# A change to a kernel

A Trainium2 kernel in raw Bass. Each change is traced through the code before it is run; then its result is given, and at the end why.

## The inputs

From the reference program:

~~~python
D_MODEL = 1024
BATCH = 1
SEQ = 512
DEPTH = 1
DEC_BATCH = 8
DEC_SEQ = 8
PAST_LEN = 4096
PAGE_SIZE = 128
H_M = 4
DH_M = D_MODEL // (2 * H_M)
W_M = H_M * DH_M
H_F = 8
DH_F = D_MODEL // (2 * H_F)
W_F = H_F * DH_F
D_MIX = W_M + W_F
N_IN = 4 * W_M + 2 * H_M + 3 * W_F + H_F
D_FF = -(-8 * D_MODEL // (3 * 256)) * 256
CHUNK = 128
Q_BLOCK = 128
FOX_F_BIAS = 4.0
EPS = 1e-6
kernel_name = 'hymba_mlstm_fox_decode_step'
_drawn_inputs = setup_inputs
def setup_inputs(seed: int = 0) -> dict:
    key = jax.random.key(seed)
    ks = jax.random.split(key, 24)
    n_pages = PAST_LEN // PAGE_SIZE
    n_pool = (DEC_BATCH * n_pages * 5) // 4
    nrm = lambda kk, shape, s=1.0: s * jax.random.normal(kk, shape, jnp.float32)
    return {
        'x_prompt': nrm(ks[0], (BATCH, SEQ, D_MODEL)),
        'x_sample': nrm(ks[1], (DEC_BATCH, DEC_SEQ, D_MODEL)),
        'cache_fox_k': nrm(ks[2], (DEPTH, n_pool, PAGE_SIZE, H_F, DH_F)),
        'cache_fox_v': nrm(ks[3], (DEPTH, n_pool, PAGE_SIZE, H_F, DH_F)),
        'cache_fox_logf': jax.nn.log_sigmoid(nrm(ks[4], (DEPTH, n_pool, PAGE_SIZE, H_F)) + FOX_F_BIAS),
        'page_table': jax.random.permutation(ks[5], n_pool)[: DEC_BATCH * n_pages].reshape(DEC_BATCH, n_pages).astype(jnp.int32),
        'state_mlstm_C': nrm(ks[6], (DEPTH, DEC_BATCH, H_M, DH_M, DH_M), 0.5),
        'state_mlstm_n': nrm(ks[7], (DEPTH, DEC_BATCH, H_M, DH_M), 0.5),
        'state_mlstm_m': nrm(ks[8], (DEPTH, DEC_BATCH, H_M)),
        'norm_mix_g': 1.0 + nrm(ks[9], (DEPTH, D_MODEL), 0.01),
        'w_in': nrm(ks[10], (DEPTH, D_MODEL, N_IN), D_MODEL ** -0.5),
        'b_m_igate': nrm(ks[11], (DEPTH, H_M), 0.1),
        'b_m_fgate': jnp.linspace(3.0, 6.0, H_M)[None, :] + nrm(ks[12], (DEPTH, H_M), 0.1),
        'b_f_fgate': FOX_F_BIAS + nrm(ks[13], (DEPTH, H_F), 0.1),
        'mlstm_head_g': 1.0 + nrm(ks[14], (DEPTH, W_M), 0.01),
        'w_out': nrm(ks[15], (DEPTH, D_MIX, D_MODEL), D_MIX ** -0.5),
        'norm_ffn_g': 1.0 + nrm(ks[16], (DEPTH, D_MODEL), 0.01),
        'w_gate': nrm(ks[17], (DEPTH, D_MODEL, D_FF), D_MODEL ** -0.5),
        'w_up': nrm(ks[18], (DEPTH, D_MODEL, D_FF), D_MODEL ** -0.5),
        'w_down': nrm(ks[19], (DEPTH, D_FF, D_MODEL), D_FF ** -0.5),
        'norm_final_g': 1.0 + nrm(ks[20], (D_MODEL,), 0.01),
    }
def setup_inputs(seed=0):
    import zlib
    import numpy as np
    out = dict(_drawn_inputs(seed))
    spreads = {}
    factors = {'cache_fox_logf': 3.644,
     'norm_mix_g': 2.931,
     'mlstm_head_g': 8.0,
     'norm_ffn_g': 8.0,
     'norm_final_g': 5.872}
    for name, (base, spread) in spreads.items():
        noise = np.random.default_rng([zlib.crc32(name.encode()), seed]).standard_normal(out[name].shape)
        drawn = base * np.exp(spread * noise) if base else spread * noise
        out[name] = jnp.asarray(drawn.astype(out[name].dtype))
    for name, factor in factors.items():
        out[name] = (out[name] * factor).astype(out[name].dtype)
    return out
~~~

## The kernel

This version passes the check below. Parts that the changes do not touch are left out, as marked.

~~~python
from contextlib import ExitStack
import numpy as np
import concourse.bass as bass
from concourse import mybir
F32 = mybir.dt.float32
F32R = mybir.dt.float32r
I32 = mybir.dt.int32
ALU = mybir.AluOpType
ACT = mybir.ActivationFunctionType
AX = mybir.AxisListType
P = 128
D = 1024
KT = D // P
SEQ, DB, DS = 512, 8, 8
NS = DB * DS
T = SEQ + NS
TH = T // 2
ST = SEQ // P
HM, DM = 4, 128
HF, DF = 8, 64
NJ = HF // 2
# ... lines 22 to 27 left out
PAST = PAGES * PAGE
EPS = 1e-6
NEG = -1e30
ROWS_F, ROWS_FF = 32, 64
GR = ROWS_FF + HF
QM, KM, VM, OM, QF, KF, VF = 0, 4, 8, 12, 16, 20, 24
NT_IN = 28
# ... lines 35 to 47 left out
def constants():
    s, t = np.arange(P)[:, None], np.arange(P)[None, :]
    causal_t = np.where(s <= t, 0.0, NEG)
    causal_n = np.where(t <= s, 0.0, NEG)
    s6, t6 = np.arange(NS)[:, None], np.arange(NS)[None, :]
    causal_s = np.full((P, NS), NEG)
    causal_s[:NS] = np.where((s6 <= t6) & (s6 // DS == t6 // DS), 0.0, NEG)
    block = np.zeros((P, DB))
    block[:NS] = s6 // DS == np.arange(DB)[None, :]
    new_mask = np.full((P, DB, NS), NEG)
    for b in range(DB):
        for q in range(DS):
            for h in range(HF):
# ... lines 61 to 68 stand in the diff
    sel8[np.arange(HF), np.arange(HF)] = 1.0
    selq = np.repeat(np.eye(HF), DS, axis=1)
    reset = np.ones(T)
    reset[0] = 0.0
    reset[SEQ::DS] = 0.0
    rows = np.zeros((HF, HM * P + HF * P + NS + 2 * T))
    rows[:HM, :HM * P] = sel4.reshape(HM, -1)
    rows[:, HM * P:HM * P + HF * P] = sel8.reshape(HF, -1)
    rows[:, HM * P + HF * P:HM * P + HF * P + NS] = selq
# ... lines 78 to 84 stand in the diff
    with ctx:
        def sb(name, shape, dt=F32):
            return ctx.enter_context(nc.sbuf_tensor(name, shape, dt))
        def sem(name):
            return ctx.enter_context(nc.semaphore(name))
        PS = ctx.enter_context(nc.psum_tensor("PS", [P, 8, 512], F32))
        wide = sb("wide", [P, WIDE_COLS])
        rowc = sb("rowc", [HF, ROW_COLS])
        gains = sb("gains", [P, 3 * KT + HM])
        epsc = sb("epsc", [P, 1])
        o = 0
        ident = wide[:, o:o + P]; o += P
        causal_t = wide[:, o:o + P]; o += P
        causal_n = wide[:, o:o + P]; o += P
        causal_s = wide[:, o:o + NS]; o += NS
        block_of = wide[:, o:o + DB]; o += DB
# ... lines 101 to 107 stand in the diff
        selq = rowc[:, o:o + NS]; o += NS
        keep = rowc[:, o:o + T]; o += T
        drop = rowc[:, o:o + T]
        qbd = sb("qbd", [P, 2, NJ, NS])
        kf_new = sb("kf_new", [P, NJ, NS])
        qf_new = sb("qf_new", [P, NJ, NS])
        vf_new = sb("vf_new", [NS, HF * DF])
        bias_new = sb("bias_new", [NS, DB, NS])
        ptab = sb("ptab", [1, DB * PAGES], I32)
        pidx = sb("pidx", [P, 2], I32)
        pgs = sb("pgs", [P, 2, HF])
        gbias = sb("gbias", [GR, 1])
        wg = sb("wg", [P, KT, GR])
        m_top = sb("m_top", [HM, T])
        emt = sb("emt", [HM, T])
        winter = sb("winter", [HM, NS])
        ca = sb("ca", [ROWS_F + HM, T])
        cat = sb("cat", [P, ST + 1, ROWS_F + HM])
        lff = sb("lff", [HF, T])
        ncf = sb("ncf", [HF, T])
        mst = sb("mst", [HM, DB])
        dec = sb("dec", [HM, DB])
        nml = sb("nml", [HM, 1])
        mout = sb("mout", [HM, 1 + DB])
# ... lines 132 to 138 stand in the diff
        sri = sb("sri", [P, 2])
        osb = sb("osb", [P, HF * DF])
        fmx = sb("fmx", [P, 5, ST])
        base = -(-nc.sbuf_base // 32) * 32
        arena = sb("arena", [P, ARENA])
        assert nc.sbuf_base == base + 4 * ARENA
        at = [0]
        def take(words):
            at[0] += words
            assert at[0] <= ARENA, at[0]
            return arena[:, at[0] - words:at[0]]
# ... lines 150 to 160 left out
        mixT = xT
# ... lines 162 to 166 left out
        PT = take(NT_IN * T).rearrange("p (n t) -> p n t", n=NT_IN)
        at[0] = X_AT
        lg = take(2 * HF * PAGE).rearrange("p (a h k) -> p a h k", a=2, h=HF)
        gu, gd = (take(T)[0:GR] for _ in range(2))
        at[0] = ROWS_AT
        gx, ge = (take(T)[0:GR] for _ in range(2))
        li, lfm, bm, mt, mprev, a0 = (take(T)[0:HM] for _ in range(6))
        at[0] = ACT_AT
        sq = take(2 * T).rearrange("p (a t) -> p a t", a=2)
        rb = take(T)
        at[0] = H_AT
        knat, vnat, fnat = (take((ST + 1) * 512).rearrange("p (i c) -> p i c", i=ST + 1) for _ in range(3))
        at[0] = W_AT
        ctm = take(HM * DB * DM).rearrange("p (h b v) -> p h b v", h=HM, b=DB)
# ... lines 181 to 196 stand in the diff
        ncm = take(512).rearrange("p (i s) -> p i s", i=ST)
        pts = take(2 * 512).rearrange("p (i s) -> p i s", i=2)
        at[0] = H_AT
        scp = take(ST * 512).rearrange("p (i s) -> p i s", i=ST)
        pp = take(ST * 512).rearrange("p (i s) -> p i s", i=ST)
        assert at[0] <= H_AT + 2 * (ST + 1) * 512
        at[0] = H_AT
        kring = [take(PC * NJ * P).rearrange("p (g j k) -> p g j k", g=PC, j=NJ) for _ in range(4)]
# ... lines 205 to 215 left out
        bias = [take(PAST) for _ in range(2)]
        at[0] = W_AT
        w_raw = [take(WSLOT) for _ in range(2)]
# ... lines 219 to 223 left out
        stage = take(2 * T).rearrange("p (a t) -> p a t", a=2)
        bscr = nc.dram_tensor("bias_scratch", [DB, HF, PAST], F32, kind="Internal").ap()
        names = """const_in x_in0 x_in1 x_in2 x_in3 x_again small_in state_in idx_in lg_in w_in0 w_in1
            k_in0 k_in1 k_in2 k_in3 k_first0 k_first1 k_first2 k_first3
            v_last0 v_last1 v_last2 v_last3 v_in0 v_in1 v_in2 v_in3 bias_in0 bias_in1 bias_out out_dma zeroed
            sq_ready sq_used root_done rinv_done h_ready
# ... lines 230 to 237 stand in the diff
            y_ready y_out passed""".split()
        S = {n: sem(n) for n in names}
        x_in = [S[f"x_in{i}"] for i in range(4)]
        w_in = [S["w_in0"], S["w_in1"]]
        k_in = [S[f"k_in{i}"] for i in range(4)]
        v_in = [S[f"v_in{i}"] for i in range(4)]
# ... lines 244 to 246 left out
        def pair(b):
            return PS[:, b:b + 2, 0:TH]
        def halves(ap):
            return ap.rearrange("p (a t) -> p a t", a=2)
# ... lines 251 to 267 left out
        def _(sp):
            for i in range(4):
                sp.dma_start(xT[:, 2 * i:2 * i + 2, :], A["x"][:, 2 * i:2 * i + 2, :]).then_inc(x_in[i], 16)
            sp.dma_start(wide[:, :], A["wide"]).then_inc(S["const_in"], 16)
            sp.dma_start(rowc[:, :], A["rows"]).then_inc(S["const_in"], 16)
            sp.dma_start(gains[:, :], A["gains"]).then_inc(S["const_in"], 16)
            sp.dma_start(wg[:, :, :], A["wgate"]).then_inc(S["small_in"], 16)
            sp.dma_start(gbias[:, :], A["gbias"]).then_inc(S["small_in"], 16)
            sp.dma_start(ptab[:, :], A["ptab"]).then_inc(S["small_in"], 16)
            sp.dma_start(mst[:, :], A["m"]).then_inc(S["small_in"], 16)
            sp.dma_start(nst[:, :, :], A["n"]).then_inc(S["small_in"], 16)
# ... lines 279 to 294 left out
            sp.dma_start(ctm[:, :, :, :], A["C"]).then_inc(S["state_in"], 16)
# ... lines 296 to 301 left out
            def load_bias(b, par, wait):
                if wait:
                    sp.wait_ge(S["sc_evac"], (b - 1) * CH)
                for h in range(HF):
                    src = bass.AP(bscr.tensor, b * (HF * PAST) + h * PAST, [[0, DS], [1, PAST]])
                    sp.dma_start(bias[par][h * DS:(h + 1) * DS, :], src).then_inc(bias_in[par], 16)
            sp.wait_ge(S["small_in"], 5 * 16)
            sp.wait_ge(S["bias_out"], 8 * 16)
# ... lines 310 to 312 left out
            sp.wait_ge(S["out_dma"], 16 * OUT_EARLY)
# ... lines 314 to 333 left out
            def x_again():
                sp.wait_ge(S["mixed"], KT)
                sp.dma_start(xT[:, :, :], A["x"]).then_inc(S["x_again"], 16)
# ... lines 337 to 342 left out
            for kt in range(KT):
                sp.wait_ge(S["y_ready"], kt + 1)
                sp.dma_start(A["o_y"][:, kt, :], y[:, kt, :]).then_inc(S["y_out"], 16)
            sp.wait_ge(S["y_out"], KT * 16)
        @blk.gpsimd
        def _(pool):
            nc.gpsimd.memset(epsc[:, :], EPS).then_inc(S["zeroed"], 1)
            nc.gpsimd.memset(ca[:, :], 0.0).then_inc(S["zeroed"], 1)
            nc.gpsimd.memset(qbd[:, :, :, :], 0.0).then_inc(S["zeroed"], 1)
            pool.dma_start(pidx[:, :], A["pidx"]).then_inc(S["idx_in"], 16)
# ... lines 353 to 365 left out
            for half in range(2):
                nc.gpsimd.indirect_dma_start(
                    lg[:, half, :, :].rearrange("p h k -> p (h k)"), None, A["logf"],
                    bass.IndirectOffsetOnAxis(ap=pidx[:, half:half + 1], axis=0)).then_inc(S["lg_in"], 16)
            split_lows(NT_IN, w_raw_in, w_hi_in, w_lo_in, WT, 0, first=1)
            pool.wait_ge(S["page_done"], 1)
            for b in range(DB):
                pool.dma_start(bscr[b].rearrange("h (g k) -> g h k", g=PAGES),
                               lg[(b % 4) * PAGES:(b % 4 + 1) * PAGES, b // 4, :, :]).then_inc(S["bias_out"], 16)
            pool.wait_ge(S["rows_ready"], 1)
            pool.dma_start(A["o_logf"], lff[:, :]).then_inc(S["out_dma"], 16)
            pool.dma_start(A["o_m"], mout[:, :]).then_inc(S["out_dma"], 16)
            pool.wait_ge(S["tile_evac"], NT_IN)
            pool.dma_start(A["o_kf"], PT[:, KF:KF + NJ, :]).then_inc(S["out_dma"], 16)
            pool.dma_start(A["o_vf"], PT[:, VF:VF + NJ, :]).then_inc(S["out_dma"], 16)
# ... lines 381 to 387 stand in the diff
                if not (isinstance(b, int) and b < 2):
                    pool.wait_ge(S["sc_done"], (b - 1) * CH)
                for p2 in range(2):
                    rows = slice(p2 * DF, p2 * DF + DF)
                    dst = stepped(qbd[rows, par, :, :], p2 * DS, [[NS + 2 * DS, NJ], [1, DS]])
                    nc.gpsimd.tensor_copy(dst, qf_new[rows, :, bass.ds(b * DS, DS)]).then_inc(S["q_ready"], 1)
# ... lines 394 to 398 left out
            pool.wait_ge(S["out_dma"], 16 * OUT_EARLY)
# ... lines 400 to 426 left out
        def _(act):
# ... lines 428 to 434 left out
            def split_high(u, s, raw, hi, words, first=False):
# ... lines 436 to 439 left out
                a.copy(hi[s][:, 0:words], raw[s][:, 0:words]).then_inc(S["wh_ready"], 1)
            def normalised(n):
                for kt in range(KT):
                    act.wait_ge(S["nh_ready"], n * KT + kt + 1)
                    a.copy(h_hi[:, kt, :], sq[:, kt % 2, :]).then_inc(S["nhi_ready"], 1)
# ... lines 445 to 451 left out
            def projected(i, ahead):
                for t in range(4):
# ... lines 454 to 458 left out
                    a.copy(dst, pair(2 * t)).then_inc(S["tile_evac"], 1)
# ... lines 460 to 465 left out
            a.activation(winter[:, :], mprev[:, SEQ:T], ACT.Exp)
            a.activation(dec[:, :], dec[:, :], ACT.Exp)
            a.activation(ca[0:HM, 0:SEQ], a0[:, 0:SEQ], ACT.Exp, bias=nml[:, 0:1])
            a.activation(ca[0:HM, SEQ:T], a0[:, SEQ:T], ACT.Exp).then_inc(S["rows_act"], 1)
            act.wait_ge(S["rows_act"], 1)
            for n in range(1, 3 * (ST + 1), 2):
                rows = P if n % (ST + 1) < ST else NS
                dst = (knat, vnat, fnat)[n // (ST + 1)]
                act.wait_ge(S["nat_done"], n + 1)
                a.copy(dst[0:rows, n % (ST + 1), :], PS[0:rows, n % 4, :]).then_inc(S["nat_out_s"], 1)
            a.activation(PT[:, OM:OM + HM, :], PT[:, OM:OM + HM, :], ACT.Sigmoid).then_inc(S["sig_ready"], 1)
            act.wait_ge(S["cat_evac"], 2)
# ... lines 478 to 491 stand in the diff
                    act.wait_ge(S["mg_ready"], n + 1)
                    if n >= 2:
                        act.wait_ge(S["mst_ready"], n - 1)
                    ab = cat[0:rows, i, ROWS_F + h:ROWS_F + h + 1]
                    e = a.activation(me[0:rows, n % 2, 0:w], gm[0:rows, n % 2, 0:w], ACT.Exp, bias=ab)
# ... lines 497 to 511 stand in the diff
                    act.wait_ge(S["f_max"], ST * h)
                a.copy(ncb, PS[:, 0, :]).then_inc(S["fb_evac"], 1)
            for h in range(HF):
                if h == 0:
                    fox_biases(0)
                for i in range(ST):
# ... lines 518 to 521 left out
                    a.activation(pp[:, i, 0:w], scp[:, i, 0:w], ACT.Exp, bias=fmx[:, 2, i:i + 1],
# ... lines 523 to 525 left out
                for j in range(ST):
# ... lines 527 to 530 left out
                    a.copy(pts[:, j % 2, j * P:SEQ], PS[:, 5 + j % 2, j * P:SEQ]).then_inc(S["ft_evac"], 1)
                act.wait_ge(S["fo_done"], (h + 1) * ST)
                rows = slice((h % 2) * DF, (h % 2) * DF + DF)
                a.copy(mixT[rows, NJ + h // 2, 0:SEQ], PS[0:DF, 7, :]).then_inc(S["fo_evac"], 1)
            act.wait_ge(S["fo_done"], HF * ST)
            act.wait_ge(S["out_dma"], 16 * OUT_EARLY)
            act.wait_ge(S["new_copied"], 3)
            a.copy(vn_hi[0:NS, :], vf_new[:, :]).then_inc(S["vh_ready"], 1)
            def sample(b):
                first = isinstance(b, int) and b == 0
                for c in range(CH + 1):
                    if c < CH:
# ... lines 543 to 549 left out
                        a.activation(probs[0:NS, c % 3, 0:n], scores[0:NS, c * 512:c * 512 + n], ACT.Exp,
                                     bias=snm[:, 1:2], accum_out=ssum[:, c:c + 1]).then_inc(S["p_ready"], 1)
# ... lines 552 to 579 left out
            for kt in range(KT):
                a.copy(h_hi[:, kt, :], mixT[:, kt, :]).then_inc(S["nhi_ready"], 1)
# ... lines 582 to 591 left out
            for r, n in enumerate(ROUNDS):
                def hidden(i, ahead, u0=u0, f0=f0):
                    for t in range(2):
# ... lines 595 to 600 left out
                        a.activation(halves(stage[:, t, :]), pair(4 * t), ACT.Silu).then_inc(S["silu_done"], 1)
# ... lines 602 to 616 left out
        def _(dve):
            v = nc.vector
            def square(kt, u, t):
# ... lines 620 to 622 left out
                v.tensor_tensor(stage[:, t, :], x_tile, x_tile, ALU.mult).then_inc(S["sq_ready"], 1)
            def norm(n, highs):
                dve.wait_ge(S["root_done"], n + 1)
                v.reciprocal(rb, rb).then_inc(S["rinv_done"], 1)
                dve.wait_ge(S["rinv_done"], n + 1)
                def scaled(kt, out, done):
                    v.scalar_tensor_tensor(out=out, in0=xT[:, kt, :],
                                           scalar=gains[:, n * KT + kt:n * KT + kt + 1],
                                           in1=rb, op0=ALU.mult, op1=ALU.mult).then_inc(S[done], 1)
# ... lines 632 to 699 left out
            v.tensor_scalar(ncf[:, :], ncf[:, :], -1.0, None, ALU.mult).then_inc(S["rows_ready"], 1)
            dve.wait_ge(S["lg_in"], 32)
            for half in range(2):
                for h in range(HF):
                    last = v.tensor_tensor_scan(lg[:, half, h, :], ones, lg[:, half, h, :], 0.0, ALU.mult, ALU.add)
            last.then_inc(S["page_step"], 1)
# ... lines 706 to 708 left out
            for half in range(2):
                last = v.scalar_tensor_tensor(
# ... lines 711 to 713 left out
            last.then_inc(S["page_done"], 1)
# ... lines 715 to 720 left out
            v.tensor_copy(qf_new[:, :, :], PT[:, QF:QF + NJ, SEQ:T]).then_inc(S["new_copied"], 1)
            v.tensor_copy(kf_new[:, :, :], PT[:, KF:KF + NJ, SEQ:T]).then_inc(S["new_copied"], 1)
# ... lines 723 to 731 left out
            v.tensor_copy(cat[0:NS, ST, :], PS[0:NS, 4, ST * R:(ST + 1) * R]).then_inc(S["cat_evac"], 1)
# ... lines 733 to 741 left out
            dve.wait_ge(S["bias_out"], 8 * 16)
            dve.wait_ge(S["out_dma"], 16 * 4)
            mdv = [0]
            def mstep(ins):
                mdv[0] += 1
                ins.then_inc(S["mdv"], 1)
                dve.wait_ge(S["mdv"], mdv[0])
            def weigh(h, i):
                n = h * (ST + 1) + i
                rows, w = (P, SEQ - i * P) if i < ST else (NS, NS)
                dve.wait_ge(S["me_ready"], n + 1)
                dve.wait_ge(S["ms_done"], n + 1)
                if n >= 2:
# ... lines 755 to 774 stand in the diff
                    if n >= 2:
                        dve.wait_ge(S["me_ready"], n - 1)
                    v.tensor_tensor(gm[0:rows, n % 2, 0:w], nmb[0:rows, i * P:i * P + w],
                                    causal_t if i < ST else causal_s[0:NS, :], ALU.add)\
                        .then_inc(S["mg_ready"], 1)
# ... lines 780 to 811 stand in the diff
                ins.then_inc(S["f_dve"], 1)
                dve.wait_ge(S["f_dve"], fd[0])
            for h in range(HF):
                dve.wait_ge(S["fb_evac"], h + 1)
                fstep(v.tensor_tensor(ncm[:, :, :], ncb.rearrange("p (i s) -> p i s", i=ST),
                                      causal_n.unsqueeze(1).broadcast_to([P, ST, P]), ALU.add))
# ... lines 818 to 830 left out
                for i in range(ST):
                    dve.wait_ge(S["f_exp"], h * ST + i + 1)
                    fstep(v.reciprocal(fmx[:, 4, i:i + 1], fmx[:, 3, i:i + 1]))
                    v.tensor_scalar(pp[:, i, 0:(i + 1) * P], pp[:, i, 0:(i + 1) * P], fmx[:, 4, i:i + 1], None,
                                    ALU.mult).then_inc(S["f_pn"], 1)
# ... lines 836 to 839 left out
            dve.wait_ge(S["out_dma"], 16 * OUT_EARLY)
# ... lines 841 to 843 left out
            def score(b, par, c):
# ... lines 845 to 856 left out
                else:
                    nb = bias_new[:, bass.ds(b, 1), :].rearrange("p a k -> p (a k)")
                    v.tensor_tensor(chunk, PS[0:NS, c % 3, 0:n], nb, ALU.add).then_inc(S["sc_evac"], 1)
# ... lines 860 to 872 left out
            def sample(b, par, qk, pv, ot):
# ... lines 874 to 887 left out
                if qk:
# ... lines 889 to 894 left out
                    v.tensor_scalar(snm[:, 1:2], snm[:, 0:1], -1.0, None, ALU.mult).then_inc(S["mx_ready"], 1)
                if pv:
                    low_probs(b - 1, NCH)
                    dve.wait_ge(S["p_ready"], b * CH)
                    v.tensor_reduce(sri[0:NS, 0:1], ssum[:, :], AX.X, ALU.add).then_inc(S["sum_read"], 1)
                    dve.wait_ge(S["sum_read"], b * 1)
                    v.reciprocal(sri[0:NS, 1:2], sri[0:NS, 0:1])
                    v.reciprocal(sri[NS:2 * NS, 1:2], sri[0:NS, 0:1]).then_inc(S["sum_ready"], 1)
# ... lines 903 to 920 left out
            def residual(u0, evacuated, squares=None):
                with dve.Fori(0, KT // 2) as i:
                    for t in range(2):
                        dve.wait_ge(S["unit_done"], i * 2 + (u0 + t + 1))
                        dst = xT[:, bass.ds(i * 2 + t, 1), :].rearrange("p a (g t) -> p (a g) t", g=2)
                        v.tensor_tensor(dst, pair(2 * t), dst, ALU.add).then_inc(S["tile_evac"], 1)
# ... lines 927 to 952 left out
        def _(pe):
            mm = nc.tensor.matmul
            def ssq(n, kt, t):
                pe.wait_ge(S["sq_ready"], kt + (n * KT + 1))
                for g in range(2):
                    last = mm(PS[:, 4 + g, 0:TH], ones, stage[:, t, g * TH:(g + 1) * TH],
                              start=(isinstance(kt, int) and kt == 0), stop=(isinstance(kt, int) and kt == KT - 1))
                last.then_inc(S["sq_used"], 1)
            def product_step(bk, hi, lo, x_hi, x_lo, kt, kts):
                for n, (w, x) in enumerate(((hi, x_hi), (hi, x_lo), (lo, x_hi))):
                    for g in range(2):
                        last = mm(PS[:, bk + g, 0:TH], w(kt), x[:, kt, g * TH:(g + 1) * TH],
                                  start=(kt == 0 and n == 0), stop=(kt == kts - 1 and n == 2))
                return last
            def product(bk, hi, lo, x_hi, x_lo, kts):
                for kt in range(kts):
                    last = product_step(bk, hi, lo, x_hi, x_lo, kt, kts)
# ... lines 970 to 977 left out
            for kt in range(KT + 2):
                if kt < KT:
                    pe.wait_ge(S["nh_ready"], kt + 1)
                    for g in range(2):
                        last = mm(PS[0:GR, 6 + g, 0:TH], wg[:, kt, :], sq[:, kt % 2, g * TH:(g + 1) * TH],
                                  start=(kt == 0), stop=(kt == KT - 1))
                    last.then_inc(S["wg_used"], 1)
                if kt >= 2:
# ... lines 986 to 988 left out
                    for t in range(2):
                        last = product_step(2 * t, weight_tile(w_hi_in, t, 0, KT), weight_tile(w_lo_in, t, 0, KT),
                                            h_hi, h_lo, kt - 2, KT)
                        if kt - 2 == KT - 1:
                            last.then_inc(S["unit_done"], 1)
# ... lines 994 to 1011 left out
            for n in range(3 * (ST + 1)):
# ... lines 1013 to 1016 left out
                for c in range(4):
                    last = nc.tensor.transpose(PS[0:w, n % 4, c * P:(c + 1) * P], PT[:, t0 + c, i * P:i * P + w],
                                               ident)
                last.then_inc(S["nat_done"], 1)
# ... lines 1021 to 1025 left out
                nc.tensor.transpose(PS[0:w, 4, i * R:(i + 1) * R], ca[:, i * P:i * P + w], ident[0:R, 0:R])
            pe.wait_ge(S["page_done"], 1)
            for h in range(HM):
                mm(PS[:, 5, 32 + h * DB:32 + (h + 1) * DB], sel4[:, h * P:(h + 1) * P], dec[:, :],
                   start=True, stop=True)
            mm(PS[0:NS, 5, 64:64 + NS], selq, ncf[:, SEQ:T], start=True, stop=True).then_inc(S["cat_done"], 1)
            pe.wait_ge(S["cat_evac"], 2)
# ... lines 1033 to 1098 stand in the diff
                    pe.wait_ge(S["fb_evac"], h)
                mm(PS[:, 0, :], sel8[:, h * P:(h + 1) * P], ncf[:, 0:SEQ], start=True, stop=True)\
                    .then_inc(S["fb_done"], 1)
                for i in range(ST):
                    if h:
                        pe.wait_ge(S["f_max"], (h - 1) * ST + i + 1)
                    mm(PS[:, 1 + i, 0:(i + 1) * P], PT[rows, QF + h // 2, i * P:(i + 1) * P],
                       PT[rows, KF + h // 2, 0:(i + 1) * P], start=True, stop=True).then_inc(S["fs_done"], 1)
            def fox_outputs(h):
                def turn(j):
# ... lines 1109 to 1111 left out
                    for t in range(j, ST):
                        last = nc.tensor.transpose(PS[:, 5 + j % 2, t * P:(t + 1) * P], pp[:, t, j * P:(j + 1) * P],
                                                   ident)
                    last.then_inc(S["ft_done"], 1)
# ... lines 1116 to 1138 left out
            def keys_by_queries(b, par, c):
# ... lines 1140 to 1150 left out
                for j in range(NJ):
                    keys = kring[c % 4][:, :, j, :] if c < NCH else kf_new[:, j, :]
                    last = mm(PS[0:NS, c % 3, 0:w], qbd[:, par, j, :], keys, start=(j == 0), stop=(j == NJ - 1))
                last.then_inc(S["sc_done"], 1)
            def turn_probs(b, c):
# ... lines 1156 to 1159 left out
                for g in range(PC if c < NCH else 1):
                    w = P if c < NCH else NS
                    last = nc.tensor.transpose(PS[0:w, 3 + c % 3, g * NS:(g + 1) * NS],
                                               probs[0:NS, c % 3, g * P:g * P + w], ident[0:NS, 0:NS])
                last.then_inc(S["pt_done"], 1)
            def values(b, c):
# ... lines 1166 to 1168 left out
                if c < NCH:
                    for g in range(PC):
# ... lines 1171 to 1173 left out
                        last = mm(PS[:, 6, :], p_t[c % 3][:, g, :], v_lo[c % 4][:, g, :], start=False, stop=False)
                else:
                    mm(PS[:, 6, :], p_t[c % 3][0:NS, 0, :], vn_hi[0:NS, :], start=False, stop=False)
                    last = mm(PS[:, 6, :], p_t[c % 3][0:NS, 0, :], vn_lo[0:NS, :], start=False, stop=True)
                last.then_inc(S["pv_done"], 1)
            def turn_out(b):
# ... lines 1180 to 1182 left out
                for j in range(NJ):
                    last = mm(PS[:, 7, j * NS:(j + 1) * NS], osb[:, j * P:(j + 1) * P], fold, start=True, stop=True)
                last.then_inc(S["ot_done"], 1)
# ... lines 1186 to 1221 left out
            for n in ROUNDS:
                def hidden(i, u0=u0, f0=f0):
                    for s in range(2):
# ... lines 1225 to 1228 left out
                        for kt in range(KT):
                            if first and s == 0:
                                pe.wait_ge(S["h_ready"], KT + kt + 1)
                            for t in range(2):
                                last = product_step(4 * s + 2 * t, weight_tile(w_hi, s, t, KT),
                                                    weight_tile(w_lo, s, t, KT), h_hi, h_lo, kt, KT)
                                if kt == KT - 1:
                                    last.then_inc(S[("gate_done", "unit_done")[t]], 1)
# ... lines 1237 to 1245 left out
def kernel(**inputs):
# ... lines 1247 to 1265 left out
    wide, rows = constants()
# ... lines 1267 to 1301 left out
    A = {k: nc.dram_tensor("in_" + k, a.shape, mybir.dt.from_np(a.dtype), kind="ExternalInput").ap()
         for k, a in arrays.items()}
    for k, s in outs.items():
        A[k] = nc.dram_tensor(k, s, F32, kind="ExternalOutput").ap()
# ... lines 1306 to 1322 left out
~~~

## The check

Each version is built for the chip and then run in the instruction-level simulator with its race detector on. The run must end, and the outputs must be finite and agree with the reference within bounds. A version can fail by a data race, a semaphore race, a deadlock, NaN or inf, wrong values, a read of memory that it has not written, or a refusal by the build. The simulator fills memory that was never written with NaN and refuses most reads of bytes that still belong to an earlier tile. The race detector takes semaphore waits and drains, with what follows from them, as order. Queue order serves between TensorE's matmuls and transposes, except in the row-tile case below; on another engine it does not order a compute instruction's write after an earlier compute instruction's read, whatever the distance. It also counts as data races, when nothing orders them, two engines on one PSUM bank and 32-partition quadrant, reads included; two matmuls from different row tiles of one tiling mode into one bank and quadrant; and two Pool instructions in which different Q7 cores both read or both write the same 16 partitions, the cores being counted from each operand's start partition. A wait on an engine's compute instruction covers its earlier compute instructions. Most reads of SBUF or PSUM bytes last written under another tensor's name are refused, padding included.

## Change 1, to the kernel above

~~~diff
--- before.py
+++ after.py
@@ -61,8 +61,10 @@
                 new_mask[h * DS + q, b, b * DS:b * DS + q + 1] = 0.0
     suffix = (s >= t) & (s // PAGES == t // PAGES)
     fold = np.concatenate([np.eye(NS), np.eye(NS)])
+    one_at = np.zeros((P, 2 * HM - 1))
+    one_at[:, HM - 1] = 1.0
     wide = np.concatenate([np.eye(P), causal_t, causal_n, causal_s, block, new_mask.reshape(P, -1),
-                           suffix, np.ones((P, P)), fold], axis=1).astype(np.float32)
+                           suffix, np.ones((P, P)), fold, one_at], axis=1).astype(np.float32)
     sel4 = np.zeros((HM, HM, P))
     sel4[np.arange(HM), np.arange(HM)] = 1.0
     sel8 = np.zeros((HF, HF, P))
@@ -78,7 +80,7 @@
     rows[:, HM * P + HF * P + NS:HM * P + HF * P + NS + T] = reset
     rows[:, HM * P + HF * P + NS + T:] = (1.0 - reset) * NEG
     return wide, rows.astype(np.float32)
-WIDE_COLS = 3 * P + NS + DB + DB * NS + 2 * P + NS
+WIDE_COLS = 3 * P + NS + DB + DB * NS + 2 * P + NS + 2 * HM - 1
 ROW_COLS = HM * P + HF * P + NS + 2 * T
 def build(nc, A):
     ctx = ExitStack()
@@ -101,7 +103,8 @@
         new_mask = wide[:, o:o + DB * NS].rearrange("p (b k) -> p b k", b=DB); o += DB * NS
         suffix = wide[:, o:o + P]; o += P
         ones = wide[:, o:o + P]; o += P
-        fold = wide[:, o:o + NS]
+        fold = wide[:, o:o + NS]; o += NS
+        one_at = wide[:, o:o + 2 * HM - 1]
         o = 0
         sel4 = rowc[0:HM, o:o + HM * P]; o += HM * P
         sel8 = rowc[:, o:o + HF * P]; o += HF * P
@@ -132,7 +135,7 @@
         decb = sb("decb", [P, HM, DB])
         nst = sb("nst", [P, HM, DB])
         nnew = sb("nnew", [P, HM, DB])
-        ctp = sb("ctp", [P, HM, DM + 1])
+        ctp = sb("ctp", [P, HM, DM + 1 + DB])
         smx = sb("smx", [NS, CH])
         snm = sb("snm", [NS, 2])
         ssum = sb("ssum", [NS, CH])
@@ -181,16 +184,19 @@
         at[0] = ROWS_AT
         me = take(2 * 512).rearrange("p (i t) -> p i t", i=2)
         mstt = take(2 * 512).rearrange("p (i t) -> p i t", i=2)
-        da = take(T); dr = take(T); hh = take(T)
         gm = take(2 * P).rearrange("p (i t) -> p i t", i=2)
+        hs = take(HM * T).rearrange("p (h t) -> p h t", h=HM)
         at[0] = PT_AT + VM * T
-        nmb = take(T); emb = take(T); hs = take(T)
+        nmb = take(T)
         vw = take(ST * (P + 1)).rearrange("p (i c) -> p i c", i=ST)
+        den, rden = (take(T)[0:HM] for _ in range(2))
         assert at[0] <= PT_AT + OM * T
         at[0] = PT_AT + VF * T
-        wib = take(NS); nq = take(NS); ts1 = take(NS); ts2 = take(NS); hn = take(NS)
+        wib = take(2 * NS).rearrange("p (i t) -> p i t", i=2)
+        nq = take(NS); ts1 = take(NS)
         wm = take(DB)
         vmk = take(DB * P).rearrange("p (b v) -> p b v", b=DB)
+        rnorm = take(T)[0:HM]
         assert at[0] <= ROWS_AT
         at[0] = ROWS_AT
         ncb = take(512)
@@ -230,8 +236,8 @@
             gate_evac gate_step gate_act rows_ready rows_act wg_used page_step page_sum page_done
             unit_done gate_done tile_evac silu_done act_ready act_hi_done act_done wh_ready wl_ready nh_ready nhi_ready mixed sig_ready qk_scaled new_copied
             nat_done nat_out_v nat_out_s cat_done cat_evac newb_ready
-            mb_done mb_evac vw_ready mg_ready me_ready ms_done mst_ready mnd_done mint_done mden_ready
-            mda_ready mdv hs_ready mss_done mroot mmix ct_done ct_out
+            mb_done mb_evac vw_ready mg_ready me_ready ms_done mst_ready mnd_done mint_done num_out hn_ready
+            squared den_abs mdv mss_done ms2_ready mroot mf_ready mf_done mmix ct_done ctp_out ct_out
             fb_done fb_evac fs_done f_dve f_max f_exp f_pn ft_done ft_evac fo_done fo_evac
             q_ready sc_done sc_evac max_step mx_ready p_ready pt_done ph_ready pl_ready vh_ready vl_ready vn_ready
             sum_read sum_ready pv_done o_ready ot_done ot_evac
@@ -381,7 +387,7 @@
             pool.wait_ge(S["ct_out"], HM)
             pool.dma_start(A["o_C"], ctm[:, :, :, :]).then_inc(S["out_dma"], 16)
             pool.dma_start(A["o_n"], nnew[:, :, :]).then_inc(S["out_dma"], 16)
-            pool.dma_start(A["o_Cp"], ctp[:, :, :]).then_inc(S["out_dma"], 16)
+            pool.dma_start(A["o_Cp"], ctp[:, :, 0:DM + 1]).then_inc(S["out_dma"], 16)
             pool.wait_ge(S["new_copied"], 2)
             pool.wait_ge(S["zeroed"], 3)
             def queries(b, par):
@@ -478,14 +484,20 @@
             act.wait_ge(S["nat_out_v"], 8)
             act.wait_ge(S["nat_out_s"], 7)
             act.wait_ge(S["out_dma"], 16 * 4)
+            act.wait_ge(S["bias_out"], 8 * 16)
+            def head_rows(h):
+                act.wait_ge(S["mb_done"], h + 1)
+                if h >= 2:
+                    act.wait_ge(S["hn_ready"], h - 1)
+                a.activation(halves(nmb), pair(0), ACT.Copy, scale=-1.0).then_inc(S["mb_evac"], 1)
+                a.copy(wib[:, h % 2, :], PS[:, 1, TH:TH + NS]).then_inc(S["mb_evac"], 1)
+            def square_head(h):
+                act.wait_ge(S["hn_ready"], h + 1)
+                act.wait_ge(S["num_out"], h + 1)
+                a.activation(hs[:, h, :], mixT[:, h, :], ACT.Square).then_inc(S["squared"], 1)
+            head_rows(0)
             for h in range(HM):
-                act.wait_ge(S["mb_done"], h + 1)
-                if h:
-                    act.wait_ge(S["mmix"], h)
-                a.activation(halves(nmb), pair(0), ACT.Copy, scale=-1.0).then_inc(S["mb_evac"], 1)
-                a.copy(halves(emb), pair(2)).then_inc(S["mb_evac"], 1)
-                a.copy(wib, PS[:, 3, TH:TH + NS]).then_inc(S["mb_evac"], 1)
-                act.wait_ge(S["mb_evac"], 3 * h + 3)
+                act.wait_ge(S["mb_evac"], 2 * h + 2)
                 for i in range(ST + 1):
                     n = h * (ST + 1) + i
                     rows, w = (P, P) if i < ST else (NS, NS)
@@ -497,15 +509,21 @@
                     if i < ST - 1:
                         e = a.activation(me[:, n % 2, P:SEQ - i * P], nmb[:, (i + 1) * P:SEQ], ACT.Exp, bias=ab)
                     e.then_inc(S["me_ready"], 1)
+                if h + 1 < HM:
+                    head_rows(h + 1)
                 act.wait_ge(S["mnd_done"], h * (ST + 1) + ST)
-                a.activation(da[:, 0:SEQ], PS[:, 7, :], ACT.Abs).then_inc(S["mda_ready"], 1)
-                act.wait_ge(S["mden_ready"], h + 1)
-                a.activation(da[:, SEQ:T], ts2, ACT.Abs).then_inc(S["mda_ready"], 1)
-                act.wait_ge(S["mss_done"], h + 1)
-                a.activation(halves(dr), pair(0), ACT.Sqrt, bias=epsc[:, 0:1], scale=1.0 / DM)\
-                    .then_inc(S["mroot"], 1)
-            act.wait_ge(S["mmix"], HM)
-            act.wait_ge(S["ct_out"], HM)
+                a.copy(mixT[:, h, 0:SEQ], PS[:, 6, :]).then_inc(S["num_out"], 1)
+                act.wait_ge(S["ct_done"], 2 * h + 1)
+                a.copy(ctp[:, h, :], PS[:, 4, 0:P + 1 + DB]).then_inc(S["ctp_out"], 1)
+                if h:
+                    square_head(h - 1)
+            a.activation(den[:, 0:SEQ], PS[0:HM, 7, :], ACT.Abs).then_inc(S["den_abs"], 1)
+            square_head(HM - 1)
+            a.activation(den[:, SEQ:T], den[:, SEQ:T], ACT.Abs).then_inc(S["den_abs"], 1)
+            act.wait_ge(S["ms2_ready"], 1)
+            a.activation(rnorm, rnorm, ACT.Sqrt, bias=epsc[0:HM, 0:1], scale=1.0 / DM).then_inc(S["mroot"], 1)
+            act.wait_ge(S["ct_done"], 2 * HM)
+            act.wait_ge(S["mst_ready"], HM * (ST + 1))
             def fox_biases(h):
                 act.wait_ge(S["fb_done"], h + 1)
                 if h:
@@ -755,20 +773,17 @@
                     dve.wait_ge(S["mnd_done"], n - 1)
                 v.tensor_tensor(mstt[0:rows, n % 2, 0:w], PS[0:rows, 4 + n % 2, 0:w], me[0:rows, n % 2, 0:w],
                                 ALU.mult).then_inc(S["mst_ready"], 1)
+            def states(h):
+                v.tensor_tensor(ctm[:, h], ctm[:, h], decb[:, h, :].unsqueeze(2).broadcast_to([P, DB, P]), ALU.mult)
+                mstep(v.tensor_tensor(nnew[:, h, :], nst[:, h, :], decb[:, h, :], ALU.mult))
+                dve.wait_ge(S["ct_done"], 2 * h + 2)
+                c2 = ctm[:, h].rearrange("p (a b) v -> p a (b v)", a=2)
+                v.tensor_tensor(c2, PS[:, 2:4, :], c2, ALU.add)
+                dve.wait_ge(S["ctp_out"], h + 1)
+                v.tensor_tensor(nnew[:, h, :], ctp[:, h, DM + 1:], nnew[:, h, :], ALU.add)\
+                    .then_inc(S["ct_out"], 1)
             for h in range(HM):
-                dve.wait_ge(S["mb_evac"], 3 * (h + 1))
-                if h:
-                    dve.wait_ge(S["ct_done"], 2 * h)
-                mstep(v.tensor_scalar(wm[0:NS, :], block_of[0:NS, :], cat[0:NS, ST, h:h + 1], None, ALU.mult))
-                v.tensor_tensor(vw[:, :, 0:P], vnat[:, 0:ST, h * P:(h + 1) * P],
-                                cat[:, 0:ST, h:h + 1].broadcast_to([P, ST, P]), ALU.mult)
-                v.tensor_copy(vw[:, :, P], cat[:, 0:ST, h])
-                v.tensor_tensor(vmk[0:NS], vnat[0:NS, ST, h * P:(h + 1) * P].unsqueeze(1).broadcast_to([NS, DB, P]),
-                                wm[0:NS, :].unsqueeze(2).broadcast_to([NS, DB, P]), ALU.mult)
-                v.tensor_tensor(nq.rearrange("p (b q) -> p b q", b=DB),
-                                PT[:, QM + h, SEQ:T].rearrange("p (b q) -> p b q", b=DB),
-                                nst[:, h, :].unsqueeze(2).broadcast_to([P, DB, DS]), ALU.mult)\
-                    .then_inc(S["vw_ready"], 1)
+                dve.wait_ge(S["mb_evac"], 2 * (h + 1))
                 for i in range(ST + 1):
                     n = h * (ST + 1) + i
                     rows, w = (P, P) if i < ST else (NS, NS)
@@ -780,32 +795,48 @@
                     if i >= 1:
                         weigh(h, i - 1)
                 weigh(h, ST)
+                if h:
+                    states(h - 1)
+                mstep(v.tensor_scalar(wm[0:NS, :], block_of[0:NS, :], cat[0:NS, ST, h:h + 1], None, ALU.mult))
+                v.tensor_tensor(vw[:, :, 0:P], vnat[:, 0:ST, h * P:(h + 1) * P],
+                                cat[:, 0:ST, h:h + 1].broadcast_to([P, ST, P]), ALU.mult)
+                v.tensor_copy(vw[:, :, P], cat[:, 0:ST, h])
+                v.tensor_tensor(vmk[0:NS], vnat[0:NS, ST, h * P:(h + 1) * P].unsqueeze(1).broadcast_to([NS, DB, P]),
+                                wm[0:NS, :].unsqueeze(2).broadcast_to([NS, DB, P]), ALU.mult)
+                v.tensor_tensor(nq.rearrange("p (b q) -> p b q", b=DB),
+                                PT[:, QM + h, SEQ:T].rearrange("p (b q) -> p b q", b=DB),
+                                nst[:, h, :].unsqueeze(2).broadcast_to([P, DB, DS]), ALU.mult)\
+                    .then_inc(S["vw_ready"], 1)
                 dve.wait_ge(S["mint_done"], h + 1)
-                v.tensor_tensor(ts1, PS[:, 2, 0:NS], wib, ALU.mult)
-                mstep(v.tensor_tensor(ts2, PS[:, 3, 0:NS], wib, ALU.mult))
-                dve.wait_ge(S["mnd_done"], (h + 1) * (ST + 1))
-                v.tensor_tensor(ts2, PS[:, 1, 0:NS], ts2, ALU.add).then_inc(S["mden_ready"], 1)
-                v.tensor_tensor(hn, PS[:, 0, 0:NS], ts1, ALU.add)
-                dve.wait_ge(S["mda_ready"], 2 * (h + 1))
-                mstep(v.tensor_tensor(da, da, emb, ALU.max))
-                mstep(v.reciprocal(dr, da))
-                v.tensor_tensor(hh[:, 0:SEQ], PS[:, 6, :], dr[:, 0:SEQ], ALU.mult)
-                mstep(v.tensor_tensor(hh[:, SEQ:T], hn, dr[:, SEQ:T], ALU.mult))
-                v.tensor_tensor(hs, hh, hh, ALU.mult).then_inc(S["hs_ready"], 1)
-                dve.wait_ge(S["ct_done"], 2 * h + 1)
-                v.tensor_copy(ctp[:, h, :], PS[:, 4, 0:P + 1])
-                v.tensor_tensor(ctm[:, h], ctm[:, h], decb[:, h, :].unsqueeze(2).broadcast_to([P, DB, P]), ALU.mult)
-                mstep(v.tensor_tensor(nnew[:, h, :], nst[:, h, :], decb[:, h, :], ALU.mult))
-                dve.wait_ge(S["ct_done"], 2 * h + 2)
-                c2 = ctm[:, h].rearrange("p (a b) v -> p a (b v)", a=2)
-                v.tensor_tensor(c2, PS[:, 2:4, :], c2, ALU.add)
-                v.tensor_tensor(nnew[:, h, :], PS[:, 5, 0:DB], nnew[:, h, :], ALU.add).then_inc(S["ct_out"], 1)
-                dve.wait_ge(S["mroot"], h + 1)
-                mstep(v.reciprocal(dr, dr))
-                mstep(v.scalar_tensor_tensor(out=hh, in0=hh, scalar=gains[:, 3 * KT + h:3 * KT + h + 1], in1=dr,
-                                             op0=ALU.mult, op1=ALU.mult))
-                v.tensor_tensor(mixT[:, h, :], hh, PT[:, OM + h, :], ALU.mult).then_inc(S["mmix"], 1)
-            dve.wait_ge(S["mmix"], HM)
+                v.tensor_tensor(ts1, PS[:, 0, TH + NS:TH + 2 * NS], wib[:, h % 2, :], ALU.mult)
+                carried = (rden if h else den)[:, SEQ:T]
+                mstep(v.tensor_tensor(carried, PS[0:HM, 1, TH + 2 * NS:TH + 3 * NS], winter[:, :], ALU.mult))
+                if h:
+                    mstep(v.tensor_tensor(den[:, SEQ:T], den[:, SEQ:T], carried, ALU.add))
+                mstep(v.tensor_tensor(den[:, SEQ:T], PS[0:HM, 1, TH + NS:TH + 2 * NS], den[:, SEQ:T], ALU.add))
+                v.tensor_tensor(mixT[:, h, SEQ:T], PS[:, 0, TH:TH + NS], ts1, ALU.add).then_inc(S["hn_ready"], 1)
+            states(HM - 1)
+            dve.wait_ge(S["den_abs"], 2)
+            mstep(v.tensor_tensor(den, den, emt[:, :], ALU.max))
+            mstep(v.reciprocal(rden, den))
+            mstep(v.tensor_tensor(rnorm, rden, rden, ALU.mult))
+            dve.wait_ge(S["mss_done"], 1)
+            v.tensor_tensor(halves(rnorm), PS[0:HM, 5:7, 0:TH], halves(rnorm), ALU.mult).then_inc(S["ms2_ready"], 1)
+            for h in range(HM):
+                dve.wait_ge(S["squared"], h + 1)
+                last = v.scalar_tensor_tensor(out=mixT[:, h, :], in0=mixT[:, h, :],
+                                              scalar=gains[:, 3 * KT + h:3 * KT + h + 1], in1=PT[:, OM + h, :],
+                                              op0=ALU.mult, op1=ALU.mult)
+            mstep(last)
+            dve.wait_ge(S["mroot"], 1)
+            mstep(v.reciprocal(rnorm, rnorm))
+            v.tensor_tensor(rnorm, rnorm, rden, ALU.mult).then_inc(S["mf_ready"], 1)
+            for h in range(HM):
+                dve.wait_ge(S["mf_done"], h + 1)
+                v.tensor_tensor(halves(mixT[:, h, :]), halves(mixT[:, h, :]), pair((5, 2)[h % 2]), ALU.mult)\
+                    .then_inc(S["mmix"], 1)
+            dve.wait_ge(S["mnd_done"], HM * (ST + 1))
+            dve.wait_ge(S["ct_done"], 2 * HM)
             fd = [0]
             def fstep(ins):
                 fd[0] += 1
@@ -1033,66 +1064,85 @@
             pe.wait_ge(S["nat_out_v"], 8)
             pe.wait_ge(S["nat_out_s"], 7)
             pe.wait_ge(S["state_in"], 16)
+            def head_rows(h):
+                hc = slice(h * P, (h + 1) * P)
+                for g in range(2):
+                    mm(PS[:, g, 0:TH], sel4[:, hc], m_top[:, g * TH:(g + 1) * TH], start=True, stop=True)
+                mm(PS[:, 1, TH:TH + NS], sel4[:, hc], winter[:, :], start=True, stop=True)\
+                    .then_inc(S["mb_done"], 1)
+            def logits(h, i):
+                n = h * (ST + 1) + i
+                if n >= 2:
+                    pe.wait_ge(S["mst_ready"], n - 1)
+                if h and i == 0:
+                    pe.wait_ge(S["ctp_out"], h)
+                rows = P if i < ST else NS
+                end = SEQ if i < ST else T
+                mm(PS[0:rows, 4 + n % 2, 0:end - i * P], PT[:, KM + h, i * P:i * P + rows],
+                   PT[:, QM + h, i * P:end], start=True, stop=True).then_inc(S["ms_done"], 1)
+            def outputs(h, i):
+                n, hc, row = h * (ST + 1) + i, slice(h * P, (h + 1) * P), one_at[:, HM - 1 - h:2 * HM - 1 - h]
+                pe.wait_ge(S["mst_ready"], n + 1)
+                if h and i == 0:
+                    pe.wait_ge(S["num_out"], h)
+                    pe.wait_ge(S["hn_ready"], h)
+                if i < ST:
+                    mm(PS[:, 6, i * P:SEQ], vnat[:, i, hc], mstt[:, n % 2, 0:SEQ - i * P],
+                       start=(i == 0), stop=(i == ST - 1))
+                    mm(PS[0:HM, 7, i * P:SEQ], row, mstt[:, n % 2, 0:SEQ - i * P],
+                       start=(h == 0 and i == 0), stop=(h == HM - 1 and i == ST - 1)).then_inc(S["mnd_done"], 1)
+                else:
+                    mm(PS[:, 0, TH:TH + NS], vnat[0:NS, ST, hc], mstt[0:NS, n % 2, 0:NS], start=True, stop=True)
+                    mm(PS[0:HM, 1, TH + NS:TH + 2 * NS], row[0:NS, :], mstt[0:NS, n % 2, 0:NS],
+                       start=True, stop=True).then_inc(S["mnd_done"], 1)
+            head_rows(0)
             for h in range(HM):
                 hc = slice(h * P, (h + 1) * P)
-                if h:
-                    pe.wait_ge(S["mroot"], h)
-                    pe.wait_ge(S["ct_out"], h)
-                    pe.wait_ge(S["hs_ready"], h)
-                for g in range(2):
-                    mm(PS[:, g, 0:TH], sel4[:, hc], m_top[:, g * TH:(g + 1) * TH], start=True, stop=True)
-                    mm(PS[:, 2 + g, 0:TH], sel4[:, hc], emt[:, g * TH:(g + 1) * TH], start=True, stop=True)
-                mm(PS[:, 3, TH:TH + NS], sel4[:, hc], winter[:, :], start=True, stop=True)\
-                    .then_inc(S["mb_done"], 1)
-                def logits(i):
-                    n = h * (ST + 1) + i
+                logits(h, 0)
+                logits(h, 1)
+                for i in range(ST + 1):
                     if i >= 2:
-                        pe.wait_ge(S["mst_ready"], n - 1)
-                    rows = P if i < ST else NS
-                    end = SEQ if i < ST else T
-                    mm(PS[0:rows, 4 + n % 2, 0:end - i * P], PT[:, KM + h, i * P:i * P + rows],
-                       PT[:, QM + h, i * P:end], start=True, stop=True).then_inc(S["ms_done"], 1)
-                def outputs(i):
-                    n = h * (ST + 1) + i
-                    pe.wait_ge(S["mst_ready"], n + 1)
-                    if i < ST:
-                        mm(PS[:, 6, i * P:SEQ], vnat[:, i, hc], mstt[:, n % 2, 0:SEQ - i * P],
-                           start=(i == 0), stop=(i == ST - 1))
-                        mm(PS[:, 7, i * P:SEQ], ones, mstt[:, n % 2, 0:SEQ - i * P],
-                           start=(i == 0), stop=(i == ST - 1)).then_inc(S["mnd_done"], 1)
-                    else:
-                        mm(PS[:, 0, 0:NS], vnat[0:NS, ST, hc], mstt[0:NS, n % 2, 0:NS], start=True, stop=True)
-                        mm(PS[:, 1, 0:NS], ones[0:NS, :], mstt[0:NS, n % 2, 0:NS], start=True, stop=True)\
-                            .then_inc(S["mnd_done"], 1)
-                logits(0)
-                logits(1)
-                pe.wait_ge(S["mb_evac"], 3 * (h + 1))
+                        logits(h, i)
+                    if i >= 1:
+                        outputs(h, i - 1)
+                pe.wait_ge(S["mb_evac"], 2 * h + 2)
+                outputs(h, ST)
+                if h + 1 < HM:
+                    head_rows(h + 1)
+                    pe.wait_ge(S["mb_evac"], 2 * h + 4)
                 pe.wait_ge(S["vw_ready"], h + 1)
                 for b in range(DB):
-                    mm(PS[:, 2, b * DS:(b + 1) * DS], ctm[:, h, b, :], PT[:, QM + h, SEQ + b * DS:SEQ + (b + 1) * DS],
-                       start=True, stop=True)
-                mm(PS[:, 3, 0:NS], ones, nq, start=True, stop=True).then_inc(S["mint_done"], 1)
-                for i in range(ST + 1):
-                    if i >= 2:
-                        logits(i)
-                    if i >= 1:
-                        outputs(i - 1)
-                outputs(ST)
+                    mm(PS[:, 0, TH + NS + b * DS:TH + NS + (b + 1) * DS], ctm[:, h, b, :],
+                       PT[:, QM + h, SEQ + b * DS:SEQ + (b + 1) * DS], start=True, stop=True)
+                mm(PS[0:HM, 1, TH + 2 * NS:TH + 3 * NS], one_at[:, HM - 1 - h:2 * HM - 1 - h], nq,
+                   start=True, stop=True).then_inc(S["mint_done"], 1)
                 for i in range(ST):
-                    last = mm(PS[:, 4, 0:P + 1], knat[:, i, hc], vw[:, i, :], start=(i == 0), stop=(i == ST - 1))
+                    mm(PS[:, 4, 0:P + 1], knat[:, i, hc], vw[:, i, :], start=(i == 0), stop=(i == ST - 1))
+                mm(PS[:, 4, P + 1:P + 1 + DB], knat[0:NS, ST, hc], wm[0:NS, :], start=True, stop=True)\
+                    .then_inc(S["ct_done"], 1)
+                if h:
+                    pe.wait_ge(S["ct_out"], h)
+                for g in range(2):
+                    last = mm(PS[:, 2 + g, :], knat[0:NS, ST, hc],
+                              vmk[0:NS, 4 * g:4 * g + 4, :].rearrange("p b v -> p (b v)"), start=True, stop=True)
                 last.then_inc(S["ct_done"], 1)
-                pe.wait_ge(S["mden_ready"], h + 1)
+            pe.wait_ge(S["num_out"], HM)
+            for h in range(HM):
+                pe.wait_ge(S["squared"], h + 1)
                 for g in range(2):
-                    mm(PS[:, 2 + g, :], knat[0:NS, ST, hc],
-                       vmk[0:NS, 4 * g:4 * g + 4, :].rearrange("p b v -> p (b v)"), start=True, stop=True)
-                mm(PS[:, 5, 0:DB], knat[0:NS, ST, hc], wm[0:NS, :], start=True, stop=True)\
-                    .then_inc(S["ct_done"], 1)
-                pe.wait_ge(S["hs_ready"], h + 1)
+                    last = mm(PS[0:HM, 5 + g, 0:TH], one_at[:, HM - 1 - h:2 * HM - 1 - h],
+                              hs[:, h, g * TH:(g + 1) * TH], start=(h == 0), stop=(h == HM - 1))
+            last.then_inc(S["mss_done"], 1)
+            pe.wait_ge(S["mf_ready"], 1)
+            pe.wait_ge(S["ct_out"], HM)
+            for h in range(HM):
+                if h >= 2:
+                    pe.wait_ge(S["mmix"], h - 1)
                 for g in range(2):
-                    last = mm(PS[:, g, 0:TH], ones, hs[:, g * TH:(g + 1) * TH], start=True, stop=True)
-                last.then_inc(S["mss_done"], 1)
-            pe.wait_ge(S["mroot"], HM)
-            pe.wait_ge(S["ct_out"], HM)
+                    last = mm(PS[:, (5, 2)[h % 2] + g, 0:TH], sel4[:, h * P:(h + 1) * P],
+                              rnorm[:, g * TH:(g + 1) * TH], start=True, stop=True)
+                last.then_inc(S["mf_done"], 1)
+            pe.wait_ge(S["mmix"], HM)
             def fox_scores(h):
                 rows = slice((h % 2) * DF, (h % 2) * DF + DF)
                 if h:
~~~

### Trace

1. Hunks in order.
 - constants/WIDE_COLS: `one_at` [128,7], column HM-1=3 all ones, appended to `wide`.
 - build views: `fold` advances `o`; `one_at` is the last 7 columns.
 - `ctp` grows to DM+1+DB=137 columns per head.
 - Arena: `da, dr, hh, emb, ts2, hn` go; `hs` becomes [P,4,T] in ROWS_AT; `den, rden` [4,T] follow `vw`; `wib` doubles; `rnorm` [4,T] is new.
 - Semaphores renamed; the `o_Cp` DMA takes 0:129.
 - ACT, DVE and PE mLSTM loops: deferred normalisation, denominators of four heads in rows 0..3 of bank 7.

2. Shapes. T=576, TH=288, NS=64, ST=4. WIDE_COLS gains 7 and so does the concatenation. `one_at[:, 3-h:7-h]` is 4 wide with its one at index 3-(3-h)=h, so the product fills row h and adds zeros to the others. The `row[0:NS,:]` operand has K=64, matching `mstt[0:NS]`.

3. Space. VM region: 4 to OM=12-8... VM=8, OM=12 gives 4T=2304 words: nmb 576 + vw 4*129=516 + den, rden 1152 = 2244, fits. VF region: VF=24 to 28 is 2304 words: wib 128 + nq 64 + ts1 64 + wm 8 + vmk 1024 + rnorm 576 = 1864, fits if ROWS_AT follows PT, and the assert guards it. ROWS_AT: me 1024 + mstt 1024 + gm 256 + hs 2304 = 4608 words; formerly 1024+1024+1728+256=4032. The rows view there holds 8T=4608 words (gx, ge, li, lfm, bm, mt, mprev, a0), so the new end equals the existing end exactly.

4. Are those row buffers still live? `a0`, `mprev` are read by ACT before `rows_act`; `hs` overlaps words 2304..4608, which are bm(part), mt, mprev, a0. `hs` is written by ACT in `square_head(0)`, after its own `act.wait_ge(S["rows_act"], 1)`. DVE reads of bm and mt precede DVE's `mg_ready`, on which ACT waits. `o_m` comes from `mout`. Closed on printed reads.

5. PSUM map. Bank 0: nmb columns 0:288, num sample 288:352, carried values 352:416. Bank 1: m_top 0:288, winter 288:352, sample den 352:416, nq 416:480. Banks 2,3: state outer products. 4,5: logits. 6: numerator. 7: denominator. All columns stay below 512. The flags clear a bank's bits, not data, and each of the bank 0/1 products is a lone start+stop, so no open group shares these banks. Bank 4: `ctp` group in 0:129 stops, then 129:137 single: clears bits after the group closed. Bank 7: start only at h=0,i=0 over 0:512; later i and heads have bits set for all columns. Good: rows 0..3 in quadrant 0 accumulate.

6. Who touches banks 0/1 together? Head 0: PE `head_rows(0)` then `mb_done`=1; ACT reads pair(0) and winter, `mb_evac`=2. PE `outputs(0,4)` writes bank 0 after `mb_evac>=2`. Then `head_rows(1)` writes banks 0,1 on PE in queue order; ACT reads after `mb_done>=2`; PE waits `mb_evac>=4` before the ctm products. DVE reads bank 0 and 1 after `mint_done>=1`. PE next touches them at `outputs(1,4)`. Ordered behind `outputs(1,0)`'s `hn_ready>=1`. Its own `mb_evac>=4` is met. The read of bank 1 den precedes hn_ready in DVE order, covered. At h=3, `mb_evac` is 8 and no head_rows follows. The sample numerator at 288:352 survives head_rows(1): winter goes to bank 1 288:352, bank 0 rows to 0:288. Bank 1 den at 352:416 survives.

7. nmb and wib reuse. ACT `head_rows(1)` overwrites nmb after ACT's last exp of head 0 in its queue. Queue order does not order a write after an earlier read on ACT: exps for i<3 read nmb. Is there a wait covering it? In head_rows(1): `mb_done>=2`; PE issued it after `outputs(0,4)`, which waited `mst_ready>=5`; DVE weigh n=4 waited `me_ready>=5`. So ACT's exps are complete and DVE's reads of nmb (gm add, mg_ready) preceded. Closed. wib[h%2]: at h=2 `hn_ready>=1` closes ts1's read.

8. Deadlock walk, head 0. PE logits 0,1; DVE gm n=0,1; ACT exp; DVE weigh; PE outputs. PE loop: i=2 logits waits mst_ready>=1. outputs(0,4) needs mst_ready 5. ACT afterwards: head_rows(1) waits mb_done 2, PE gives it. Then `mnd_done>=4`, num_out=1, `ct_done>=1` needs vw_ready=1 from DVE. Then ctp_out=1. Head 1 at ACT: mb_evac>=4, its own. PE head 0 tail: h=0 skips `ct_out`; ct_done=2. Head 1 logits(1,0) n=5: mst_ready>=4, ctp_out>=1, bank 5; logits(1,1) n=6 bank 4 follows. DVE head 1: mb_evac 4, weigh, then states(0): ct_done>=2, ctp_out>=1, ct_out=1. PE head 1: ct_out>=1 before banks 2,3. No cycle. ACT square_head(0) in head 1 waits hn_ready 1, num_out 1. DVE's hn_ready 2 needs mint_done 2, needing mb_evac 6 from ACT head_rows(2) at the end of ACT's exps of head 1; head_rows(2) waits hn_ready>=1. Fine.

9. DVE overwrites of vw, wm, vmk, nq at head 1: PE's head 0 readers end at ct_done 2, waited in states(0). mint (nq) is earlier on PE. At head 0, formerly DVE waited ct_done as well. ctm scaled in states(0): the read by PE's mint products is covered by mint_done>=1. nnew from nst likewise; mstep then add. c2 addition reads ctm after the multiply: the mstep after it covers the earlier multiply.

10. Do the deferred reads of nnew and `ctp` cross? ctp_out h+1 for DVE's reading of ctp 129:137. Good. Bank 4 read by ACT against PE: ACT waits ct_done 2h+1; PE's next bank 4 or 5 write after `ctp_out>=h`. Bank 4 vs DVE weigh: n=5 is bank 5. Before the ctp product, head 0's logits n=4 are in bank 4, mst_ready 5 taken. Head 1: last n=9 bank 5, n=8 bank 4, mst_ready 10. Fine.

11. Bank 6 num: ACT copy after mnd_done 5h+4; PE rewrites after num_out>=h. Bank 7: ACT Abs reads after `mnd_done>=19` covered. PE's write of bank 7 ended. Squares sum in banks 5,6: PE waits num_out 4; bank 5's last DVE read (n=19, bank 5) passed mst_ready 20 at outputs(3,4). OK.

12. den. DVE h=0: carried = den sample, mstep, add bank 1. h≥1: rden as temp. `mstep(den add)` orders. The final mixT sample write increments hn_ready. ACT's Abs on den[:, SEQ:T] in place follows square_head(3)'s hn_ready>=4: ordered. ACT in-place read/write is one instruction. den[:,0:SEQ] is written in bank rows 0:4. `den_abs`=2 covers both. Semantics: per-head bank 1 den has row h nonzero, zeros elsewhere. But the nq product in rows other than h is zero; winter[4,64] multiplies per row, right. max(|den|, emt) row wise: matches.

13. Is a PE write to bank 1 den rows 0:4 finite elsewhere? It writes all four rows. Good. `den, rden` over VM tiles: V tiles of PT read by natural transposes, evacuated before. VF holds o_vf DMA: ACT waits out_dma 16*4, as does DVE. `bias_out` wait newly on ACT is for hs/me bytes. rnorm in VF likewise; first written by DVE.

14. Normalisation algebra. y = x·rden, rms factor 1/sqrt(mean(x²)·rden²+eps). rnorm=rden², times sum, Sqrt scale 1/128 bias eps, reciprocal, times rden. Right. `halves(rnorm)` with PS[0:4,5:7,0:288]: one PSUM input, in-place, after mstep. mixT sample: h sums; squares before gains: `squared>=h+1` gates the in-place gain; PE reads hs. `mstep(last)` covers all four. Final multiply bank pairs 5,6 and 2,3: PE waits ct_out 4 for 2,3; mf_ready implies ms2_ready read of 5,6 done. h=2 rewrites 5 after mmix 1.

15. Does x·x overflow or lose eps? x is unnormalised, exp-stabilised, finite; large rden with emt floor. fp32 suffices.

16. mixT aliases xT. mixT[:,h,0:SEQ] is now written in head 0, earlier than before, by ACT. Were xT's readers done? Projection precedes. But `lg`, `gu`, `gd` sit at X_AT: lg 2*8*128=2048 words, tiles 0..3 of mixT (576 each). lg is read by the bias_out DMAs: ACT's new `act.wait_ge(S["bias_out"], 8 * 16)` closes that, and DVE has it too. gu, gd were gate temporaries, before rows_ready.

17. The fox hand-over. ACT lost `mmix` and `ct_out` waits. It next writes `ncb` (over `me`) once `mst_ready>=20` shows DVE's last read, and bank 0 is guarded by `fb_done`, which PE gives only after `mmix>=HM`. `pp` overlies knat/vnat; ACT waits `ct_done>=8`, DVE also `mnd_done>=20`. Bank 7's Abs read is behind den_abs, hence behind mmix. `pts` over `mstt` is behind `ft_done`, after PE's own reads.

18. DVE same-engine hazards: `ts1` is followed by an mstep before its use, since a wait on a later instruction covers it. `rden` as carried at h+1 is rewritten after earlier msteps. `mixT` sample write and the in-place gain are separated by `squared`, which follows `hn_ready`. The sigmoid tiles are read after `squared`, a later ACT increment than `sig_ready`. The lines between the hunks (gm reuse, weigh's wait) are unchanged.

19. Weighing. No fault was met. The riskiest accesses are banks 0 and 1, shared by three engines; `pe.wait_ge(S["mb_evac"], 2 * h + 4)` and `pe.wait_ge(S["hn_ready"], h)` close them. The early mixT write over `lg` is closed by the added `bias_out` wait. The forecast is a pass, with some doubt left for values and for lines not printed.

Verdict before the run: it passes the check (chance of passing: 85 in 100).

### Result

The version passed the check.

## Why change 1 passed

A near version failed with a data race:

~~~text
PsumBankConflict: PSUM bank conflict (core 0): PE WRITE(PS) and the earlier Activation READ(PS) both use PSUM bank 0, partitions 0-31, and nothing orders them: the earlier instruction is Activation instruction #91 and engine PE is only synchronized with Activation instructions through #90.
Prior Instruction I-7239 : ACT Activation wait:S[mb_done]>=2 out=[dt.float32@arena_set+24576:[[41536, 128], [1, 576]]] in=[dt.float32@PS_set:[[4096, 128], [512, 2], [1, 288]], 0, -1, 0] func=ActivationFunctionType.Copy  update:S[mb_evac]++1
[cut]
~~~

From that version to this one (the hunks that bear on the fault; 5 others are left out):

~~~diff
--- before.py
+++ after.py
@@ -1105,7 +1106,9 @@
                     if i >= 1:
                         outputs(h, i - 1)
+                pe.wait_ge(S["mb_evac"], 2 * h + 2)
                 outputs(h, ST)
                 if h + 1 < HM:
                     head_rows(h + 1)
+                    pe.wait_ge(S["mb_evac"], 2 * h + 4)
                 pe.wait_ge(S["vw_ready"], h + 1)
                 for b in range(DB):
~~~

The rule is in the Trainium skill's PSUM page and in the message: two engines on one bank and 32-partition quadrant conflict, whichever columns they use. At the end of head 0, PE runs `head_rows(1)`. ACT then reads `pair(0)` (banks 0 and 1, columns 0:288) into `nmb`, and bank 1 columns 288:352 into `wib`. Next PE writes the `ctm` products to bank 0, columns 352:416, and the `nq` product to bank 1.

`vw_ready` does not order those writes after ACT's reads. DVE reaches it after `weigh(0, 4)`, which depends only on ACT's exps of head 0, and these precede the reads. The line that closes it is `pe.wait_ge(S["mb_evac"], 2 * h + 4)`: at h=0 it needs 4, met only after both copies.

The near version lacked that wait. Its message names an ACT `Copy` waiting `S[mb_done]>=2` with input `[512, 2], [1, 288]`, which is this `nmb` read. PE was synchronised through #90, one instruction short of #91. The PE write is not named; it is likely the first `ctm` product. The other added wait, `2 * h + 2`, is not needed for this pair: at h=0 ACT's exps already follow `mb_evac` 2, and at later heads the previous head's `2 * h + 4` gave the same value.

On a chip. No chip run of this version is shown, and a pass in the simulator leaves that open.

The trace in hindsight. The forecast was right. Step 6 decided it: "PE waits `mb_evac>=4` before the ctm products", the wait whose absence produced the message. Step 4 is false at "bm(part)": `hs` begins at word 1024+1024+256=2304 and `bm` at 4*576=2304, so all of `bm` is covered; the closure stands. Step 9 is loose at "At head 0, formerly DVE waited ct_done as well": the removed wait ahead of the overwrites stood under `if h:`, while the waits for `2 * h + 1` and `2 * h + 2` came later in the head. Step 13 is false at "is for hs/me bytes": the `bias_out` DMAs read `lg`, which is taken at `X_AT`, while `hs` and `me` are taken at `ROWS_AT`; the wait serves ACT's early `mixT` write, as step 16 says. Steps 13, 16 and 17 lean partly on left-out lines: V-tile readers, `gu`/`gd` uses and `X_AT`, and the fox hand-over waits. Step 15 is a judgement on values without numbers; the pass settles that doubt for these inputs in the simulator.

To carry over. When products for different consumers are packed into separate columns of one PSUM bank, check that every matmul into it is ordered after the other engines' earlier reads of that bank and 32-partition quadrant, since disjoint columns do not separate them.
